# A change to a kernel

A Trainium2 kernel in raw Bass. Each change is traced through the code before it is run; then its result is given, and at the end why.

## The inputs

From the reference program:

~~~python
D_MODEL = 1024
BATCH = 1
SEQ = 1024
DEPTH = 1
DEC_BATCH = 8
DEC_SEQ = 16
PAST_LEN = 256
CHUNK = 64
D_RNN = D_MODEL
RNN_HEADS = 16
RNN_HEAD_DIM = D_RNN // RNN_HEADS
CONV_WIDTH = 4
RG_C = 8.0
D_SGU = D_MODEL
SGU_HEADS = 8
SGU_HEAD_DIM = D_SGU // SGU_HEADS
SGU_CHUNK = 128
D_FF = 2816
D_IN = 2 * D_RNN + 2 * D_SGU + 2 * D_MODEL
N_MOD = 9
EPS = 1e-6
kernel_name = 'hybrid_rglru_sgu_stream_step'
_drawn_inputs = setup_inputs
def setup_inputs(seed: int = 0) -> dict:
    key = jax.random.key(seed)
    ks = iter(jax.random.split(key, 48))
    def nrm(shape, scale):
        return jax.random.normal(next(ks), shape, jnp.float32) * scale
    L, D = DEPTH, D_MODEL
    inp = {}
    inp['x_prompt'] = nrm((BATCH, SEQ, D), 1.0)
    inp['x_sample'] = nrm((DEC_BATCH, DEC_SEQ, D), 1.0)
    inp['cache_conv'] = nrm((L, DEC_BATCH, CONV_WIDTH - 1, D_RNN), 1.0)
    inp['state_rglru'] = nrm((L, DEC_BATCH, D_RNN), 0.5)
    inp['c_prompt'] = nrm((BATCH, D), 1.0)
    inp['c_sample'] = nrm((DEC_BATCH, D), 1.0)
    inp['w_ada_final'] = nrm((D, 2 * D), 0.5 * D ** -0.5)
    inp['b_ada_final'] = nrm((2 * D,), 0.01)
    inp['g_final'] = 1.0 + nrm((D,), 0.02)
    inp['w_ada'] = nrm((L, D, N_MOD * D), 0.5 * D ** -0.5)
    inp['b_ada'] = nrm((L, N_MOD * D), 0.01)
    inp['g_ffn1'] = 1.0 + nrm((L, D), 0.02)
    inp['w_ffn1_gate'] = nrm((L, D, D_FF), D ** -0.5)
    inp['w_ffn1_up'] = nrm((L, D, D_FF), D ** -0.5)
    inp['w_ffn1_down'] = nrm((L, D_FF, D), D_FF ** -0.5)
    inp['g_mix'] = 1.0 + nrm((L, D), 0.02)
    inp['w_in'] = nrm((L, D, D_IN), D ** -0.5)
    inp['w_conv'] = nrm((L, CONV_WIDTH, D_RNN), CONV_WIDTH ** -0.5)
    inp['b_conv'] = nrm((L, D_RNN), 0.01)
    inp['w_rg_a'] = nrm((L, RNN_HEADS, RNN_HEAD_DIM, RNN_HEAD_DIM), RNN_HEAD_DIM ** -0.5)
    inp['b_rg_a'] = nrm((L, D_RNN), 0.01)
    inp['w_rg_x'] = nrm((L, RNN_HEADS, RNN_HEAD_DIM, RNN_HEAD_DIM), RNN_HEAD_DIM ** -0.5)
    inp['b_rg_x'] = nrm((L, D_RNN), 0.01)
    a_c = jax.random.uniform(next(ks), (L, D_RNN), jnp.float32, minval=0.9, maxval=0.999)
    s = a_c ** (1.0 / RG_C)
    inp['rg_lambda'] = jnp.log(s) - jnp.log1p(-s)
    inp['ln_v_g'] = 1.0 + nrm((L, D_SGU), 0.02)
    inp['ln_v_b'] = nrm((L, D_SGU), 0.01)
    inp['w_spatial'] = nrm((L, SGU_HEADS, SGU_CHUNK, SGU_CHUNK), SGU_CHUNK ** -0.5)
    inp['b_spatial'] = 1.0 + nrm((L, SGU_HEADS, SGU_CHUNK), 0.02)
    inp['w_out'] = nrm((L, D, D), D ** -0.5)
    inp['g_ffn2'] = 1.0 + nrm((L, D), 0.02)
    inp['w_ffn2_gate'] = nrm((L, D, D_FF), D ** -0.5)
    inp['w_ffn2_up'] = nrm((L, D, D_FF), D ** -0.5)
    inp['w_ffn2_down'] = nrm((L, D_FF, D), D_FF ** -0.5)
    return inp
def setup_inputs(seed=0):
    import zlib
    import numpy as np
    out = dict(_drawn_inputs(seed))
    spreads = {}
    factors = {'b_ada_final': 4.344,
     'g_final': 27.879,
     'g_ffn1': 8.0,
     'b_rg_a': 31.585,
     'b_rg_x': 8.0,
     'ln_v_g': 23.375,
     'ln_v_b': 45.931,
     'b_spatial': 198.806,
     'g_ffn2': 23.647}
    for name, (base, spread) in spreads.items():
        noise = np.random.default_rng([zlib.crc32(name.encode()), seed]).standard_normal(out[name].shape)
        drawn = base * np.exp(spread * noise) if base else spread * noise
        out[name] = __import__('jax').numpy.asarray(drawn.astype(out[name].dtype))
    for name, factor in factors.items():
        out[name] = (out[name] * factor).astype(out[name].dtype)
    return out
~~~

## The kernel

This version passes the check below. Parts that the changes do not touch are left out, as marked.

~~~python
import numpy as np
import concourse.bass as bass
from concourse import mybir
F32 = mybir.dt.float32
F32R = mybir.dt.float32r
ALU = mybir.AluOpType
ACT = mybir.ActivationFunctionType
ds = bass.ds
P = 128
D = 1024
KT = D // P
SEQ = 1024
NS, LS = 8, 16
NSEQ = 1 + NS
TOK = SEQ + NS * LS
CH = 384
NCH = TOK // CH
PC2 = SEQ - 2 * CH
NT = TOK // P
WS_AFTER = NT + 4
SPATIAL = -(-NT // 2)
S_BANKS = (6, 7, 0, 1, 2)
DFF = 2816
NF = DFF // P
GROUPS = NF // 2
TAPS = 4
HIST = TAPS - 1
EPS = 1e-6
FIRST = 3
FIRST_HALVES = [(1, 0), (1, 1), (0, 0), (0, 1), (2, 0), (2, 1)]
LATER = 11 - FIRST
UNIT = D
RING = 6
NADA = 11 * KT
HALF = D // 2
TAIL = NSEQ + HIST * NSEQ
U_FFN1 = 0
U_V = U_FFN1 + 6 * GROUPS
U_MIX = U_V + 8
U_OUT = U_MIX + 6 * KT
U_FFN2 = U_OUT + 8
U_END = U_FFN2 + 6 * GROUPS
SHIFT1, SCALE1, GATE1, SHIFTM, SCALEM, GATEM, SHIFT2, SCALE2, GATE2, SHIFTF, SCALEF = range(11)
V_G1, V_GM, V_G2, V_GF, V_BCONV, V_WCONV, V_BA, V_BX, V_LAM = 0, 8, 16, 24, 32, 40, 72, 80, 88
NVEC = 96
XW_IN = 2 * NT
XW_FFN1 = XW_IN + 24 * GROUPS
XW_OUT = XW_FFN1 + 24
XW_FFN2 = XW_OUT + 24 * GROUPS
def build(nc, ins, outs):
    cursor = [1152]
    def at(name, shape, dtype=F32, offset=None):
        size = 4 * int(np.prod(shape[1:]))
        if offset is None:
            offset = cursor[0]
            cursor[0] += -(-size // 32) * 32
        return nc.alloc_sbuf_tensor_at(name, shape, dtype, offset=offset, align_bytes=32)
# ... lines 58 to 64 left out
    blk = at("blk", [P, 3])
    epst = at("epst", [P, 8])
    tails = at("tails", [P, KT, TAIL])
    mv = at("mv", [P, NT, 2])
    vstd = at("vstd", [P, NT + 1])
    bnst = at("bnst", [P, NT, 2, 6])
    raw = at("raw", [P, 2, UNIT])
# ... lines 72 to 102 left out
    def over_ring(name, shape):
        offset = first[0]
        first[0] += 4 * int(np.prod(shape[1:]))
        assert first[0] <= xn_at
        return at(name, shape, offset=offset)
# ... lines 108 to 141 left out
    bank = [nc.alloc_psum_tensor(f"bank{i}", [P, 512], F32) for i in range(8)]
    x_dram = nc.dram_tensor("x_dram", [P, KT, TOK], F32).ap()
    vn_dram = nc.dram_tensor("vn_dram", [NT, P, D], F32).ap()
    merged_dram = nc.dram_tensor("merged_dram", [KT, P, TOK], F32).ap()
    rg_dram = nc.dram_tensor("rg_dram", [KT, P, 2 * P], F32).ap()
    def sem(name):
        return nc.alloc_semaphore(name)
# ... lines 149 to 189 left out
    act_evicted = sem("act_evicted")
    vstd_ready = sem("vstd_ready")
    ws_hi_ready = sem("ws_hi_ready")
    xc_hi_ready = sem("xc_hi_ready")
# ... lines 194 to 213 left out
    v_stats = sem("v_stats")
    v_moments = sem("v_moments")
    v_rstd = sem("v_rstd")
    v_centred = sem("v_centred")
# ... lines 218 to 240 left out
    def samples(ap):
        return ap.rearrange("p (b l) -> p b l", b=NS)
    def per_sample(v, k):
        return ada[:, v * KT + k, 1:NSEQ].unsqueeze(2).broadcast_to([P, NS, LS])
    def prompt_scalar(v, k):
        return ada[:, v * KT + k, 0:1]
    def split_hi(act, n, par, slot):
        act.wait_ge(raw_loaded[par], raw_count(n, par))
        nc.scalar.activation(w_hi[:, slot, :], raw[:, par, :], ACT.Copy).then_inc(w_hi_ready, 1)
    def split_lo(dve, n, par, slot):
        dve.wait_ge(w_hi_ready, n + 1)
        nc.vector.tensor_tensor(w_lo[:, slot, :], raw[:, par, :], w_hi[:, slot, :].bitcast(F32),
                                ALU.subtract).then_inc(w_lo_ready, 1)
    def raw_count(n, par):
        if isinstance(n, int):
            return 16 * (n // 2 + 1)
        return n * 8 + (16 - 8 * par)
    def product(pe, out, hi, lo, mov_hi, mov_lo, first, last):
        nc.tensor.matmul(out, hi, mov_hi, start=first, stop=False, skip_group_check=True)
        nc.tensor.matmul(out, hi, mov_lo, start=False, stop=False, skip_group_check=True)
        return nc.tensor.matmul(out, lo, mov_hi, start=False, stop=last, skip_group_check=True)
    def squares_order(i):
        if i == 2:
            return ([(c, k) for k in range(KT - 2) for c in range(NCH)]
                    + [(c, k) for c in range(NCH) for k in (KT - 2, KT - 1)])
        return [(c, k) for c in range(NCH) for k in range(KT)]
    def added(i, pos):
        return i * NCH * (KT - 1) + sum(k > 0 for _, k in squares_order(i)[:pos])
    def residual_written(i, c, k):
        if i == 0:
            return 6 * (c + 1)
        if i == 2:
            if k >= KT - 2:
                return XW_OUT - 6 + 2 * c + k % 2 + 1
            return XW_FFN1 + 6 * (k // 2) + 3 * (k % 2) + c + 1
        return (XW_FFN1 if i == 1 else XW_FFN2) - KT * (NCH - c) + k + 1
    def columns(w, col, width=P):
        return w.rearrange("(k p) n -> p k n", p=P)[:, :, ds(col, width)]
    def add_squares(pool, i):
        for pos, (c, k) in enumerate(squares_order(i)):
            if k == 0:
                continue
            pool.wait_ge(squared, i * NCH * KT + pos + 1)
            if added(i, pos):
                pool.wait_ge(acc_added, added(i, pos))
            nc.gpsimd.tensor_tensor(acc[:, c, :], acc[:, c, :], sq[:, pos % 3, :], ALU.add).then_inc(acc_added, 1)
    def tile_rows(sp, t):
        rows = ins["x_prompt"].rearrange("b (n s) d -> s (b n) d", s=P)
        prompt = min(3 * t + 3, NT - 1)
        sp.dma_start(xrow[:, 3 * t:prompt, :], rows[:, 3 * t:prompt, :]).then_inc(x_loaded[t], 16)
        if prompt < 3 * t + 3:
            sp.dma_start(xrow[:, NT - 1, :], ins["x_sample"].rearrange("b s d -> (b s) d")).then_inc(x_loaded[t], 16)
    def xr_samples(t):
        return t[:, HIST + SEQ:HIST + SEQ + NS * (HIST + LS)].rearrange("p (b l) -> p b l", b=NS)
    block = nc.Block()
    with block:
        @block.sync
        def _(sp):
            def unit(n, par, src, dst=None):
                if not isinstance(n, int) or n >= 2:
                    sp.wait_ge(w_lo_ready, n - 1)
                dst = raw[:, par, :] if dst is None else dst
                sp.dma_start(dst, src).then_inc(raw_loaded[par], 16)
            def wide(par):
                return raw[:, par, :].rearrange("p (k n) -> p k n", k=KT)
# ... lines 306 to 310 left out
            def ada_half(n):
                v, half = FIRST_HALVES[n]
                if n >= 4:
                    sp.wait_ge(ada_mm, n - 3)
                sp.dma_start(w_ada_sb[:, n % 4], columns(w_ada, v * D + half * HALF, HALF))\
                  .then_inc(ada_loaded[n % 4], 16)
            sp.wait_ge(x_loaded[1], 16)
# ... lines 318 to 336 left out
                    def units(*qs):
                        for q in qs:
                            f = (q // 2) % 2 if q < 4 else q - 4
                            if q >= 4:
                                unit(n + q, f, down[ds(col + f * P, P), :])
                            else:
                                unit(n + q, q % 2, columns((gate, up)[q % 2], col + f * P), wide(q % 2))
                    def pieces(*rs):
                        if ada_cols is None:
                            return
                        w, first, c0 = ada_cols
                        for r in rs:
                            sp.wait_ge(piece_lo_ready, g * 8 + r + 1)
                            src = w.rearrange("(k p) n -> p k n", p=P)[:, 2 * (r % 4):2 * (r % 4) + 2,
                                                                      ds((g - first) * D + c0 + (r // 4) * HALF, HALF)]
                            sp.dma_start(ada_raw[:, :].rearrange("p (k n) -> p k n", k=2), src)\
                              .then_inc(piece_loaded, 16)
                    return units, pieces
                def ahead(g, ada_cols=None):
                    units, _ = group(g + 1)
                    _, pieces = group(g, ada_cols)
                    pieces(0, 1)
                    units(0, 1)
                    pieces(2, 3, 4, 5)
                    units(2, 3)
                    pieces(6, 7)
                    units(4, 5)
# ... lines 364 to 377 left out
            for q in range(8):
                half, kp = divmod(q, 4)
                unit(U_V + q, q % 2, w_v[:, 2 * kp:2 * kp + 2, 3 * D + half * HALF:3 * D + (half + 1) * HALF],
                     raw[:, q % 2, :].rearrange("p (k n) -> p k n", k=2))
                if q == 5:
# ... lines 383 to 399 left out
            def mix_units(j):
                n = U_MIX + j * 6
                for q, sec in ((0, 0), (1, 1), (2, 2)):
                    unit(n + q, q % 2, columns(w_in, sec * D + j * P), wide(q % 2))
                if not isinstance(j, int) or j > 0:
                    sp.wait_ge(vn_lo_ready, j)
                sp.dma_start(v_in[:, :].rearrange("p (t c) -> p t c", t=NT),
                             vn_dram.rearrange("t p n -> p t n")[:, :, ds(j * P, P)]).then_inc(v_loaded, 16)
                unit(n + 3, 1, rg_dram.rearrange("k p n -> (k p) n")[ds(j * P, P), :], raw[:, 1, 0:2 * P])
                for q, sec in ((4, 4), (5, 5)):
                    unit(n + q, q % 2, columns(w_in, sec * D + j * P), wide(q % 2))
            def store_merged(j):
                sp.wait_ge(merged_ready, j + 1)
                sp.dma_start(merged_dram.rearrange("k p n -> (k p) n")[ds(j * P, P), :],
                             merged[:, :]).then_inc(spilled, 16)
# ... lines 415 to 419 left out
            def store_vn(b):
                sp.wait_ge(vn_ready, 3 * b + 3)
                sp.dma_start(vn_dram.rearrange("t p n -> p t n")[:, 3 * b:3 * b + 3, :], v_all[:, 3 * b:3 * b + 3, :])\
                  .then_inc(vn_stored[b], 16)
# ... lines 424 to 469 left out
        def _(pool):
            nc.gpsimd.memset(ident[:, :], 0.0).then_inc(const_step, 1)
            nc.gpsimd.memset(ones[:, :], 1.0).then_inc(const_step, 1)
            nc.gpsimd.memset(epst[:, 0:1], EPS).then_inc(const_step, 1)
            pool.wait_ge(const_step, 3)
            nc.gpsimd.affine_select(out=ident[:, :], in_=ident[:, :], compare_op=ALU.not_equal, fill=1.0,
# ... lines 476 to 490 left out
        def _(act):
# ... lines 492 to 509 left out
            def squares(i, lo, hi):
                for pos, (c, k) in list(enumerate(squares_order(i)))[lo:hi]:
                    act.wait_ge(x_written, residual_written(i, c, k))
                    if pos >= 3 and k > 0 and added(i, pos - 2) > 0:
                        act.wait_ge(acc_added, added(i, pos - 2))
                    dst = sq[:, pos % 3, :] if k > 0 else acc[:, c, :]
                    nc.scalar.activation(dst, x[:, k, c * CH:(c + 1) * CH], ACT.Square).then_inc(squared, 1)
            def root(i, c):
                act.wait_ge(sumsq_mm, i * NCH + c + 1)
                nc.scalar.activation(acc[:, c, :], bank[6 + c % 2][:, 0:CH], ACT.Sqrt,
                                     scale=1.0 / D, bias=epst[:, 0:1]).then_inc(std_ready, 1)
            def modulate(i, c, v_shift, v_scale, final=False, blocks=range(KT)):
                if final and c > 0:
                    act.wait_ge(y_turned, 6 * c)
                width = CH if c < NCH - 1 else PC2
                for k in blocks:
# ... lines 526 to 528 left out
                    op = nc.scalar.activation(dst, tbuf[:, k % 2, 0:width], ACT.Identity,
                                              scale=prompt_scalar(v_scale, k), bias=prompt_scalar(v_shift, k))
                    if final:
                        op.then_inc(xf_ready, 1)
# ... lines 533 to 539 left out
            def norm_in_tail(i, v_shift, v_scale, final=False):
                squares(i, 0, KT)
                squares(i, KT, 2 * KT)
                root(i, 0)
                modulate(i, 0, v_shift, v_scale, final)
                root(i, 1)
                squares(i, 2 * KT, 3 * KT)
                modulate(i, 1, v_shift, v_scale, final)
                root(i, 2)
                modulate(i, 2, v_shift, v_scale, final)
            def out_rows(c):
                for s in range(NCH):
                    t = NCH * c + s
                    act.wait_ge(y_turned, 2 * t + 1)
                    if t >= 2:
                        act.wait_ge(y_stored[t % 2], 16 * (t // 2))
                    nc.scalar.activation(yrow[:, t % 2, 0:HALF], bank[(2 * t) % RING][:, :], ACT.Copy)\
                      .then_inc(yrow_act, 1)
            def ffn(base, h0, with_ada):
                def group(g, ada_piece=False, tail=None):
                    def ahead_units(*qs):
                        for q in qs:
                            split_hi(act, g * 6 + (base + RING + q), q % 2, (base + q) % RING)
                    def piece(r):
                        if not ada_piece:
                            return
                        act.wait_ge(ada_mm, g * 8 + (2 * FIRST + r))
                        if r == 4 or r == 8:
                            nc.scalar.activation(ada_row[:, :], bank[6][0:2 * NSEQ, :], ACT.Copy)\
                              .then_inc(ada_row_ready, 1)
                        if r < 8:
                            act.wait_ge(piece_loaded, g * 128 + 16 * (r + 1))
                            nc.scalar.activation(ada_hi[:, :], ada_raw[:, :], ACT.Copy).then_inc(piece_hi_ready, 1)
                    for q in range(6):
                        f, c = divmod(q, NCH)
                        if q == 0:
                            piece(0)
                        act.wait_ge(gate_mm, g * 6 + (h0 + q + 1))
                        if q >= 2:
                            act.wait_ge(h_full, g * 6 + (h0 + q - 1))
                        nc.scalar.activation(silu[:, q % 2, :], bank[c][:, 0:CH], ACT.Silu).then_inc(silu_ready, 1)
                        act.wait_ge(h_full, g * 6 + (h0 + q + 1))
                        nc.scalar.activation(h_hi[:, f, c * CH:(c + 1) * CH], hfull[:, q % 2, :], ACT.Copy)\
                          .then_inc(h_hi_ready, 1)
                        if q == 2 and not (tail and tail[0] == 3):
                            ahead_units(0, 1)
                        if q >= 2:
                            piece(q - 1)
                    piece(5)
                    if not (tail and tail[0] == 3):
                        ahead_units(2, 3)
                    piece(6)
                    piece(7)
                    piece(8)
                    if tail:
                        norm_in_tail(*tail)
                    if not (tail and tail[0] == 3):
                        act.wait_ge(down_mm, g * 24 + (h0 * 4 + 24))
                        ahead_units(4, 5)
                if with_ada:
                    with act.Fori(0, LATER) as g:
                        group(g, ada_piece=True)
                    with act.Fori(LATER, GROUPS - 1) as g:
                        group(g)
                    group(GROUPS - 1, tail=(1, SHIFTM, SCALEM))
                else:
                    with act.Fori(0, GROUPS - 1) as g:
                        group(g)
                    group(GROUPS - 1, tail=(3, SHIFTF, SCALEF, True))
            def first_rows(n):
                act.wait_ge(ada_mm, n + 1)
                if n > 0:
                    act.wait_ge(ada_folded, n)
                nc.scalar.activation(ada_row[0:NSEQ, :], bank[3 + n % 2][0:NSEQ, :], ACT.Copy)\
                  .then_inc(ada_row_ready, 1)
            def first_splits(*ns):
                for n in ns:
                    split_hi(act, n, n % 2, n % RING)
            squares(0, 0, KT)
            act.wait_ge(rg_zeroed, 1)
            for g, name in enumerate(("w_rg_a", "w_rg_x")):
                for h in range(2):
                    src = ins[name].rearrange("o (k h) i j -> h i (o k) j", h=2)[h]
                    act.dma_start(rg_sb[64 * h:64 * h + 64, :, g, 64 * h:64 * h + 64], src).then_inc(rg_loaded, 16)
            act.wait_ge(sp_step, 1)
            nc.scalar.activation(spw[:, 1, :], spw[:, 0, :], ACT.Exp, scale=-1.0).then_inc(sp_exp, 1)
            squares(0, KT, 2 * KT)
            first_rows(0)
            squares(0, 2 * KT, 3 * KT)
            first_rows(1)
            root(0, 0)
            act.wait_ge(x_turned, XW_IN)
            first_splits(0, 1)
            first_rows(2)
            root(0, 1)
            first_splits(2, 3)
            first_rows(3)
            first_rows(4)
            root(0, 2)
            first_rows(5)
            first_splits(4, 5)
            act.wait_ge(mod_step, 1)
            act.wait_ge(ada_ready, 4)
            for c in range(NCH):
                modulate(0, c, SHIFT1, SCALE1)
            ffn(U_FFN1, 0, True)
            act.wait_ge(spilled, 16)
            act.wait_ge(xn_lo_ready, 2 * NCH * KT)
            for half in range(2):
                for t in range(NT):
                    m = half * NT + t
                    act.wait_ge(v_mm, m + 1)
                    nc.scalar.activation(v_all[:, t, half * HALF:(half + 1) * HALF], bank[m % RING][:, :],
                                         ACT.Gelu_apprx_tanh).then_inc(act_evicted, 1)
                    if half == 1 and t % 3 == 2:
                        b = t // 3
                        act.wait_ge(v_moments, t + 1)
                        nc.scalar.activation(vstd[:, 3 * b:3 * b + 3], mv[:, 3 * b:3 * b + 3, 1], ACT.Sqrt,
                                             bias=epst[:, 0:1]).then_inc(vstd_ready, 1)
                    if m == WS_AFTER:
                        for w in range(2):
                            for b in range(2):
                                act.wait_ge(ws_turned, 2 * w + b + 1)
                                nc.scalar.activation(
                                    ws_parts[:, w, 4 * b:4 * b + 4, 0, :],
                                    bank[6 + b][:, :].rearrange("p (h t) -> p h t", h=4), ACT.Copy)\
                                  .then_inc(ws_hi_ready, 1)
                for n in range(U_V + 6 + 4 * half, U_V + 10 + 4 * half):
                    split_hi(act, n, n % 2, n % RING)
            def mix(j):
                def evicts(m, dst, src_bank, func, **kw):
                    return nc.scalar.activation(dst, src_bank, func, **kw).then_inc(act_evicted, 1)
                def section(first, count):
                    act.wait_ge(mix_mm, j * 21 + (first + count))
                def ahead_unit(q):
                    n = j * 6 + (U_MIX + RING + q)
                    split_hi(act, n, q % 2, (U_MIX + q) % RING)
                act.wait_ge(xr_free, j + 2)
                for c in range(NCH):
                    section(c, 1)
                    if c < NCH - 1:
                        evicts(c, xr[:, HIST + c * CH:HIST + (c + 1) * CH], bank[c][:, 0:CH], ACT.Copy)
                    else:
                        nc.scalar.activation(xr[:, HIST + c * CH:HIST + SEQ], bank[c][:, 0:PC2], ACT.Copy)
                        evicts(c, xr_samples(xr)[:, :, HIST:HIST + LS], samples(bank[c][:, PC2:CH]), ACT.Copy)
                ahead_unit(0)
                section(3, 1)
                act.wait_ge(vn_stored[0], 16)
                evicts(3, gg[:, 0:CH], bank[3][:, 0:CH], ACT.Gelu_apprx_tanh)
                act.wait_ge(conv_step, j * 8 + 8)
                nc.scalar.activation(s_hi[:, :], xc[:, :], ACT.Copy).then_inc(xc_hi_ready, 1)
                for c in (1, 2):
                    section(3 + c, 1)
                    evicts(3 + c, gg[:, c * CH:(c + 1) * CH], bank[3 + c][:, 0:CH], ACT.Gelu_apprx_tanh)
                ahead_unit(1)
                for c in range(NCH):
                    section(6 + c, 1)
                    evicts(6 + c, ug[:, c * CH:(c + 1) * CH], bank[c][:, 0:CH], ACT.Gelu_apprx_tanh)
                ahead_unit(2)
                act.wait_ge(vn_stored[1], 16)
                for c in range(NCH):
                    cols = slice(c * CH, (c + 1) * CH)
                    section(9 + 2 * c, 1)
                    evicts(9, ww[:, cols], bank[(9 + 2 * c) % RING][:, 0:CH], ACT.Sigmoid,
                           bias=blk[:, 0:1])
                    section(10 + 2 * c, 1)
                    evicts(10, ii[:, cols], bank[(10 + 2 * c) % RING][:, 0:CH], ACT.Sigmoid,
                           bias=blk[:, 1:2])
                act.wait_ge(v_loaded, j * 16 + 16)
                nc.scalar.activation(s_hi[:, :], v_in[:, :], ACT.Copy).then_inc(vn_hi_ready, 1)
                act.wait_ge(act_evicted, j * 21 + (2 * NT + 15))
                nc.scalar.activation(ww[:, :], ww[:, :], ACT.Tanh, scale=blk[:, 2:3]).then_inc(w_ready, 1)
                act.wait_ge(w_ready, j + 1)
                act.wait_ge(vn_stored[2], 48)
                nc.scalar.activation(rt[:, :], ww[:, :], ACT.Sqrt, scale=4.0).then_inc(root_ready, 1)
                ahead_unit(3)
                for s in range(2):
                    for c in range(NCH):
                        section(15 + 3 * s + c, 1)
                        if s == 1:
                            act.wait_ge(gate_applied, j * 6 + (c + 1))
                        evicts(18 + 3 * s + c, sig[:, c, :], bank[3 + c][:, 0:CH], ACT.Sigmoid)
                    ahead_unit(4 + s)
# ... lines 723 to 728 left out
            for p in range(KT // 2 - 1):
                act.wait_ge(out_mm, p + 1)
                squares(2, 6 * p, 6 * p + 6)
                for n in (U_OUT + 2 * p + 6, U_OUT + 2 * p + 7):
                    split_hi(act, n, n % 2, n % RING)
            squares(2, 18, 20)
            root(2, 0)
# ... lines 736 to 740 left out
            for n in (U_OUT + 12, U_OUT + 13):
                act.wait_ge(out_mm, KT // 2 + 2)
                split_hi(act, n, n % 2, n % RING)
            root(2, 2)
            modulate(2, 1, SHIFT2, SCALE2)
# ... lines 746 to 748 left out
        def _(dve):
# ... lines 750 to 757 left out
            def x_in(t):
                for s in range(3):
                    for b in range(2):
                        dve.wait_ge(x_turned, 6 * t + 2 * s + b + 1)
                        tile = 3 * t + s
                        nc.vector.tensor_copy(
                            x[:, 4 * b:4 * b + 4, tile * P:(tile + 1) * P],
                            bank[2 * s + b][:, :].rearrange("p (k n) -> p k n", k=4)).then_inc(x_written, 1)
# ... lines 766 to 776 left out
            def step(ins_):
                steps[0] += 1
                ins_.then_inc(sp_step, 1)
            def after():
                dve.wait_ge(sp_step, steps[0])
# ... lines 782 to 806 left out
            def scale_gain(v):
                a = ada[:, v * KT:(v + 1) * KT, :]
                g = vecT[:, gains[v]:gains[v] + KT]
                nc.vector.scalar_tensor_tensor(a, a, 1.0, g.unsqueeze(2).broadcast_to([P, KT, NSEQ]),
                                               ALU.add, ALU.mult).then_inc(mod_step, 1)
            def first_half(n):
                v, half = FIRST_HALVES[n]
                dve.wait_ge(ada_folded, n + 1)
                blocks = slice(v * KT + 4 * half, v * KT + 4 * half + 4)
                nc.vector.tensor_tensor(
                    ada[:, blocks, :],
                    bank[n % 3][:, 0:4 * NSEQ].rearrange("p (k n) -> p k n", k=4),
                    badaT[:, blocks].unsqueeze(2).broadcast_to([P, 4, NSEQ]), ALU.add).then_inc(ada_ready, 1)
            def reciprocal(i, c):
                dve.wait_ge(std_ready, i * NCH + c + 1)
                nc.vector.reciprocal(acc[:, c, :], acc[:, c, :]).then_inc(rstd_ready, 1)
            def modulate(i, c, k, v_shift, v_scale, final=False):
                cols = slice(c * CH, (c + 1) * CH)
                n = (i * NCH + c) * KT + k
                if k < KT:
# ... lines 827 to 833 left out
                    nc.vector.tensor_tensor(tbuf[:, k % 2, :], x[:, k, cols], acc[:, c, :], ALU.mult)\
                      .then_inc(t_ready, 1)
                if k > 0 and not final:
                    dve.wait_ge(xn_hi_ready, n)
                    dve.wait_ge(full_ready, n)
# ... lines 839 to 856 left out
            def modulate_chunk(i, c, *vs):
                for k in range(KT + 1):
                    modulate(i, c, k, *vs)
                if len(vs) == 3:
                    out_rows(c)
            def out_rows(c):
                for s in range(NCH):
                    t = NCH * c + s
                    dve.wait_ge(y_turned, 2 * t + 2)
                    if t >= 2:
                        dve.wait_ge(y_stored[t % 2], 16 * (t // 2))
                    nc.vector.tensor_copy(yrow[:, t % 2, HALF:D], bank[(2 * t + 1) % RING][:, :])\
                      .then_inc(yrow_dve, 1)
# ... lines 870 to 882 left out
            def ffn(base, h0, xw0, tmp0, v_gate, with_ada):
                def group(g, ada_piece=False, tail=None):
                    ahead = not (tail and tail[0] == 3)
                    def ahead_units(*qs):
                        if ahead:
                            for q in qs:
                                split_lo(dve, g * 6 + (base + RING + q), q % 2, (base + q) % RING)
                    def piece(r):
                        if ada_piece:
                            dve.wait_ge(piece_hi_ready, g * 8 + r + 1)
                            nc.vector.tensor_tensor(ada_lo[:, :], ada_raw[:, :], ada_hi[:, :].bitcast(F32),
                                                    ALU.subtract).then_inc(piece_lo_ready, 1)
                    def vector_half(half):
                        if ada_piece:
                            dve.wait_ge(ada_folded, g * 2 + (2 * FIRST + half + 1))
                            o = g * KT + (FIRST * KT + 4 * half)
                            nc.vector.tensor_tensor(
                                ada[:, ds(o, 4), :],
                                bank[7][:, half * 4 * NSEQ:(half + 1) * 4 * NSEQ].rearrange("p (k n) -> p k n", k=4),
                                badaT[:, ds(o, 4)].unsqueeze(2).broadcast_to([P, 4, NSEQ]), ALU.add)\
                              .then_inc(ada_ready, 1)
# ... lines 904 to 924 left out
                    for c in range(NCH):
                        for o in range(KT):
# ... lines 927 to 931 left out
                            if m == 9:
                                vector_half(0)
                            if tail and c == NCH - 1 and o >= 2:
                                if o == 2:
                                    reciprocal(tail[0], 0)
# ... lines 937 to 967 left out
            def state_rows():
                for b in range(2):
                    dve.wait_ge(rows_turned, 3 + b)
                    nc.vector.tensor_copy(tailrow[:, b * HALF:(b + 1) * HALF], bank[b][0:TAIL, :])\
                      .then_inc(tail_ready, 1)
# ... lines 973 to 979 left out
            def first_splits(*ns):
                for n in ns:
                    split_lo(dve, n, n % 2, n % RING)
            first_splits(0, 1)
            first_half(2)
            reciprocal(0, 1)
            first_splits(2, 3)
            first_half(3)
            first_half(4)
            reciprocal(0, 2)
            first_half(5)
            first_splits(4, 5)
            dve.wait_ge(mod_step, 1)
            dve.wait_ge(rg_stored, 16)
            for c in range(NCH):
                modulate_chunk(0, c, SHIFT1, SCALE1)
            dve.wait_ge(ada_ready, 2 * FIRST)
            dve.wait_ge(xn_lo_ready, NCH * KT)
            ffn(U_FFN1, 0, XW_IN, 0, GATE1, True)
            def normalise_v(b):
                tiles = range(3 * b, 3 * b + 3)
                dve.wait_ge(v_stats, NT + 3 * b + 3)
                for t in tiles:
                    nc.vector.bn_aggr(mv[:, t, :], bnst[:, t, :, :]).then_inc(v_moments, 1)
                dve.wait_ge(vstd_ready, b + 1)
                nc.vector.reciprocal(vstd[:, 3 * b:3 * b + 3], vstd[:, 3 * b:3 * b + 3]).then_inc(v_rstd, 1)
                dve.wait_ge(v_rstd, b + 1)
                for t in tiles:
                    nc.vector.tensor_scalar(v_all[:, t, :], v_all[:, t, :], mv[:, t, 0:1], vstd[:, t:t + 1],
                                            ALU.subtract, ALU.mult).then_inc(v_centred, 1)
                for t in tiles:
                    dve.wait_ge(v_centred, t + 1)
                    nc.vector.tensor_tensor(v_all[:, t, :], v_all[:, t, :], lng[:, :], ALU.mult).then_inc(v_scaled, 1)
                for t in tiles:
                    dve.wait_ge(v_scaled, t + 1)
                    nc.vector.tensor_tensor(v_all[:, t, :], v_all[:, t, :], lnb[:, :], ALU.add).then_inc(vn_ready, 1)
            for half in range(2):
                if half == 1:
                    dve.wait_ge(ws_loaded, 16 * (4 + NS))
                for t in range(NT):
                    dve.wait_ge(act_evicted, half * NT + t + 1)
                    nc.vector.bn_stats(bnst[:, t, half, :], v_all[:, t, half * HALF:(half + 1) * HALF])\
                      .then_inc(v_stats, 1)
                    if half * NT + t == WS_AFTER:
                        for w in range(2):
                            for b in range(2):
                                dve.wait_ge(ws_hi_ready, 2 * w + b + 1)
                                nc.vector.tensor_tensor(
                                    ws_parts[:, w, 4 * b:4 * b + 4, 1, :],
                                    bank[6 + b][:, :].rearrange("p (h t) -> p h t", h=4),
                                    ws_parts[:, w, 4 * b:4 * b + 4, 0, :].bitcast(F32),
                                    ALU.subtract).then_inc(ws_lo_ready, 1)
                    if half == 1 and t in (2, 5):
                        normalise_v(t // 3)
                if half == 0:
                    for n in range(U_V + 6, U_V + 10):
                        split_lo(dve, n, n % 2, n % RING)
            normalise_v(2)
            for n in range(U_V + 10, U_V + 14):
                split_lo(dve, n, n % 2, n % RING)
            dve.wait_ge(ws_lo_ready, 4)
            nc.vector.memset(vstd[:, NT:NT + 1], 0.0).then_inc(s_evicted, SPATIAL)
            dve.wait_ge(vn_ready, NT)
            nc.vector.memset(xr[:, 0:HIST], 0.0).then_inc(xr_free, 1)
            def mix(j):
                def ahead_unit(q):
                    split_lo(dve, j * 6 + (U_MIX + RING + q), q % 2, (U_MIX + q) % RING)
                xs = xr_samples(xr)
                nc.vector.tensor_copy(blk[:, :], vecT[:, V_BA:V_BA + 3 * KT].rearrange(
                    "p (v k) -> p v k", k=KT)[:, :, ds(j, 1)].rearrange("p v o -> p (v o)"))
                nc.vector.tensor_copy(xs[:, :, 0:HIST],
                                      histT[:, ds(j, 1), 0:NS * HIST].rearrange("p o (b w) -> p (o b) w", b=NS))\
                  .then_inc(xr_free, 1)
                dve.wait_ge(act_evicted, j * 21 + (2 * NT + NCH))
                dve.wait_ge(xr_free, j + 2)
                for w in range(TAPS):
                    tap = vecT[:, ds(j + (V_WCONV + w * KT), 1)]
                    if w > 0:
                        dve.wait_ge(conv_step, j * 8 + 2 * w)
                    pairs = ((xc[:, 0:SEQ], xr[:, w:w + SEQ]), (samples(xc[:, SEQ:TOK]), xs[:, :, w:w + LS]))
                    for dst, src in pairs:
                        if w == 0:
                            nc.vector.tensor_scalar(dst, src, tap, vecT[:, ds(j + V_BCONV, 1)],
                                                    ALU.mult, ALU.add).then_inc(conv_step, 1)
                        else:
                            nc.vector.scalar_tensor_tensor(dst, src, tap, dst, ALU.mult, ALU.add)\
                              .then_inc(conv_step, 1)
                tail = tails[:, ds(j, 1), :].rearrange("p o n -> p (o n)")
                nc.vector.tensor_copy(tail[:, NSEQ:NSEQ + HIST], xr[:, SEQ:SEQ + HIST])
                nc.vector.tensor_copy(tail[:, NSEQ + HIST:TAIL].rearrange("p (b w) -> p b w", b=NS),
                                      xs[:, :, LS:LS + HIST])
                ahead_unit(0)
                dve.wait_ge(xc_hi_ready, j + 1)
                nc.vector.tensor_tensor(s_lo[:, :], xc[:, :], s_hi[:, :].bitcast(F32), ALU.subtract)\
                  .then_inc(xc_lo_ready, 1)
                ahead_unit(1)
                ahead_unit(2)
                dve.wait_ge(vn_hi_ready, j + 1)
                nc.vector.tensor_tensor(s_lo[:, :], v_in[:, :], s_hi[:, :].bitcast(F32), ALU.subtract)\
                  .then_inc(vn_lo_ready, 1)
                dve.wait_ge(w_ready, j + 1)
                nc.vector.tensor_scalar(qn[:, :], ww[:, :], 1.0, -1.0, ALU.add, ALU.mult).then_inc(lru_step, 1)
                L = lambda k: dve.wait_ge(lru_step, j * 9 + k)
                L(1)
                nc.vector.reciprocal(qn[:, :], qn[:, :]).then_inc(lru_step, 1)
                nc.vector.tensor_tensor(ii[:, :], ii[:, :], xc[:, :], ALU.mult).then_inc(lru_step, 1)
                bias = bsb[:, ds(j, 1), :]
                for b in range(SPATIAL):
                    dve.wait_ge(s_mm, j * SPATIAL + (b + 1))
                    tiles = min(2, NT - 2 * b)
                    parts = bank[S_BANKS[b]][:, 0:tiles * 2 * P].rearrange("p (t a l) -> p t a l", t=tiles, a=2)
                    slot = sb[:, b % 2, 0:tiles * P].rearrange("p (t l) -> p t l", t=tiles)
                    if b < SPATIAL - 1:
                        nc.vector.tensor_tensor(slot, parts[:, :, 1, :], bias.broadcast_to([P, tiles, P]),
                                                ALU.add).then_inc(s_step, 1)
                    else:
                        nc.vector.tensor_tensor(samples(sb[:, b % 2, 0:P]), samples(parts[:, 0, 1, :]),
                                                bias[:, :, 0:LS].broadcast_to([P, NS, LS]), ALU.add)\
                          .then_inc(s_step, 1)
                    dve.wait_ge(s_step, j * SPATIAL + (b + 1))
# ... lines 1100 to 1149 left out
            for p in range(KT // 2 - 1):
# ... lines 1151 to 1154 left out
                for n in (U_OUT + 2 * p + 6, U_OUT + 2 * p + 7):
                    split_lo(dve, n, n % 2, n % RING)
            def last_pair(c):
                dve.wait_ge(out_mm, KT // 2 + c)
                for o in range(2):
                    add_gated(bank[3 * o + c], GATEM, KT - 2 + o, c, KT * GROUPS + KT - 2 + o + 1, o)
# ... lines 1161 to 1170 left out
            for n in (U_OUT + 12, U_OUT + 13):
                split_lo(dve, n, n % 2, n % RING)
            reciprocal(2, 2)
            dve.wait_ge(x_written, XW_OUT)
# ... lines 1175 to 1179 left out
        def _(pe):
# ... lines 1181 to 1186 left out
            def x_turn(t):
                pe.wait_ge(x_loaded[t], 16 * (1 + t // 2))
                for s in range(3):
                    for b in range(2):
                        if t > 0:
                            pe.wait_ge(x_written, 6 * (t - 1) + 2 * s + b + 1)
                        for k in range(4):
                            last = nc.tensor.transpose(bank[2 * s + b][:, k * P:(k + 1) * P],
                                                       xrow[:, 3 * t + s, (4 * b + k) * P:(4 * b + k + 1) * P],
                                                       ident[:, :])
                        last.then_inc(x_turned, 1)
# ... lines 1198 to 1207 left out
            def first_half(n):
                pe.wait_ge(ada_loaded[n % 4], 16 * (n // 4 + 1))
                if n >= 2:
                    pe.wait_ge(ada_row_ready, n - 1)
                for k in range(KT):
                    last = nc.tensor.matmul(bank[3 + n % 2][0:NSEQ, :], cT[:, k, 0:NSEQ], w_ada_sb[:, n % 4, k, :],
                                            start=k == 0, stop=k == KT - 1)
                last.then_inc(ada_mm, 1)
            def first_turn(n):
                pe.wait_ge(ada_row_ready, n + 1)
                if n >= 3:
                    pe.wait_ge(ada_ready, n - 2)
                for b in range(4):
                    last = nc.tensor.transpose(bank[n % 3][:, b * NSEQ:(b + 1) * NSEQ], ada_row[0:NSEQ, b * P:(b + 1) * P],
                                               ident[0:NSEQ, 0:NSEQ])
                last.then_inc(ada_folded, 1)
            def sums(i, c):
                pos = max(p for p, (cc, _) in enumerate(squares_order(i)) if cc == c)
                pe.wait_ge(acc_added, added(i, pos + 1))
                if c == 2:
                    pe.wait_ge(std_ready, i * NCH + 1)
                nc.tensor.matmul(bank[6 + c % 2][:, 0:CH], ones[:, :], acc[:, c, :], start=True, stop=True)\
                  .then_inc(sumsq_mm, 1)
# ... lines 1231 to 1247 left out
            def column_job(out, slot, cols, mov_hi, mov_lo):
                for k in range(KT):
                    last = product(pe, out, w_hi[:, slot, k * P:(k + 1) * P], w_lo[:, slot, k * P:(k + 1) * P],
                                   mov_hi[:, k, cols], mov_lo[:, k, cols], k == 0, k == KT - 1)
                return last
            def ffn(i, base, h0, xw0, with_ada):
                def group(g, ada_piece=False, first=False, tail=None):
                    n = g * 6 + base
                    def piece(r):
# ... lines 1257 to 1259 left out
                        for kk in range(2):
                            for part in (ada_hi, ada_lo):
                                k = 2 * (r % 4) + kk
                                last = nc.tensor.matmul(bank[6][0:2 * NSEQ, :], c_parts[:, k, :],
                                                        part[:, kk * HALF:(kk + 1) * HALF],
                                                        start=k == 0 and part is ada_hi,
                                                        stop=k == KT - 1 and part is ada_lo,
                                                        skip_group_check=True)
                        last.then_inc(ada_mm, 1)
                    def fold_half(half):
                        if not ada_piece:
                            return
                        pe.wait_ge(ada_row_ready, g * 2 + (2 * FIRST + half + 1))
                        for b in range(4):
                            o = (4 * half + b) * NSEQ
                            last = nc.tensor.matmul(bank[7][:, o:o + NSEQ], ada_row[:, b * P:(b + 1) * P], fold[:, :],
                                                    start=True, stop=True)
                        last.then_inc(ada_folded, 1)
# ... lines 1278 to 1295 left out
                    for c in range(NCH):
                        pe.wait_ge(h_lo_ready, g * 6 + (h0 + NCH + c + 1))
                        for o in range(KT):
# ... lines 1299 to 1314 left out
                            if m == 7:
                                fold_half(0)
                            if tail is not None and c == NCH - 1 and o == 1:
                                sums(tail, 0)
                    fold_half(1)
# ... lines 1320 to 1332 left out
            ffn(0, U_FFN1, 0, XW_IN, True)
            for half in range(2):
                for t in range(NT):
                    m = half * NT + t
                    pe.wait_ge(xn_lo_ready, (NCH + t // NCH + 1) * KT)
                    if m >= RING:
# ... lines 1339 to 1342 left out
                    for k in range(KT):
                        n = U_V + 4 * half + k // 2
                        if t == 0 and k % 2 == 0:
                            pe.wait_ge(w_lo_ready, n + 1)
                        w = slice((k % 2) * HALF, (k % 2 + 1) * HALF)
# ... lines 1348 to 1363 left out
            def mix(j):
                def free(m):
                    if m < 3:
                        pe.wait_ge(s_evicted, j * SPATIAL + (m + 3))
                    else:
                        pe.wait_ge(act_evicted, j * 21 + (2 * NT - 5 + m))
                def section(m, q):
                    pe.wait_ge(w_lo_ready, j * 6 + (U_MIX + q + 1))
                    for c in range(NCH):
                        free(m + c)
                        column_job(bank[(m + c) % RING][:, 0:CH], (U_MIX + q) % RING,
                                   slice(c * CH, (c + 1) * CH), xn_hi, xn_lo).then_inc(mix_mm, 1)
                section(0, 0)
                section(3, 1)
                section(6, 2)
                pe.wait_ge(w_lo_ready, j * 6 + (U_MIX + 4))
                pe.wait_ge(xc_lo_ready, j + 1)
                slot = (U_MIX + 3) % RING
                for c in range(NCH):
                    cols = slice(c * CH, (c + 1) * CH)
                    for g in range(2):
                        m = 9 + 2 * c + g
                        free(m)
                        w = slice(g * P, (g + 1) * P)
                        product(pe, bank[m % RING][:, 0:CH], w_hi[:, slot, w], w_lo[:, slot, w], s_hi[:, cols],
                                s_lo[:, cols], True, True).then_inc(mix_mm, 1)
                section(15, 4)
                pe.wait_ge(vn_lo_ready, j + 1)
                for b in range(SPATIAL):
                    if b < 2:
                        pe.wait_ge(s_evicted, j * SPATIAL + (b + 1))
                    else:
                        free(16 + b)
                    for t in range(2 * b, min(2 * b + 2, NT)):
                        cols = slice(t * P, (t + 1) * P)
                        w = ws_parts[:, int(t == NT - 1), ds(j, 1), :, :].rearrange("p o a t -> p (o a t)")
                        out = bank[S_BANKS[b]][:, (t % 2) * 2 * P:(t % 2 + 1) * 2 * P]
                        nc.tensor.matmul(out, s_hi[:, cols], w, start=True, stop=False, skip_group_check=True)
                        last = nc.tensor.matmul(out, s_lo[:, cols], w, start=False, stop=True,
                                                skip_group_check=True)
                    last.then_inc(s_mm, 1)
                section(21, 5)
# ... lines 1406 to 1409 left out
            for p in range(KT // 2 - 1):
                pe.wait_ge(w_lo_ready, U_OUT + 2 * p + 2)
                for k in range(KT):
                    pe.wait_ge(m_lo_ready, k + 1)
                    for o in range(2):
                        slot = (U_OUT + 2 * p + o) % RING
                        rows = slice(k * P, (k + 1) * P)
                        for c in range(NCH):
                            if p > 0 and k == 0:
                                pe.wait_ge(x_written, XW_FFN1 + 6 * (p - 1) + 3 * o + c + 1)
                            cols = slice(c * CH, (c + 1) * CH)
# ... lines 1421 to 1424 left out
            for c in range(NCH):
                for o in range(2):
                    pe.wait_ge(x_written, XW_OUT - 12 + 3 * o + c + 1)
                    last = column_job(bank[3 * o + c][:, 0:CH], (U_OUT + KT - 2 + o) % RING,
                                      slice(c * CH, (c + 1) * CH), xn_hi, xn_lo)
                    if c == 1 and o == 0:
                        sums(2, 0)
                last.then_inc(out_mm, 1)
# ... lines 1433 to 1460 left out
_OUTS = (("y_prompt", (1, SEQ, D)), ("y_sample", (NS, LS, D)), ("conv_prompt", (1, 1, HIST, D)),
         ("rglru_prompt", (1, 1, D)), ("sgu_v_prompt", (1, 1, P, D)), ("conv_sample", (1, NS, HIST, D)),
         ("rglru_sample", (1, NS, D)), ("sgu_v_sample", (1, NS, LS, D)))
def kernel(**inputs):
# ... lines 1465 to 1468 left out
    for name, a in inputs.items():
        arrays[f"in_{name}"] = np.ascontiguousarray(a)
        ins[name] = nc.dram_tensor(f"in_{name}", a.shape, F32, kind="ExternalInput").ap()
    for name, shape in _OUTS:
        outs[name] = nc.dram_tensor(f"out_{name}", shape, F32, kind="ExternalOutput").ap()
# ... lines 1474 to 1477 left out
~~~

## The check

Each version is built for the chip and then run in the instruction-level simulator with its race detector on. The run must end, and the outputs must be finite and agree with the reference within bounds. A version can fail by a data race, a semaphore race, a deadlock, NaN or inf, wrong values, a read of memory that it has not written, or a refusal by the build. The simulator fills memory that was never written with NaN and refuses most reads of bytes that still belong to an earlier tile. The race detector takes semaphore waits and drains, with what follows from them, as order. Queue order serves between TensorE's matmuls and transposes, except in the row-tile case below; on another engine it does not order a compute instruction's write after an earlier compute instruction's read, whatever the distance. It also counts as data races, when nothing orders them, two engines on one PSUM bank and 32-partition quadrant, reads included; two matmuls from different row tiles of one tiling mode into one bank and quadrant; and two Pool instructions in which different Q7 cores both read or both write the same 16 partitions, the cores being counted from each operand's start partition. A wait on an engine's compute instruction covers its earlier compute instructions. Most reads of SBUF or PSUM bytes last written under another tensor's name are refused, padding included.

## Change 1, to the kernel above

~~~diff
--- before.py
+++ after.py
@@ -645,17 +645,18 @@
             ffn(U_FFN1, 0, True)
             act.wait_ge(spilled, 16)
             act.wait_ge(xn_lo_ready, 2 * NCH * KT)
+            def v_deviation(b):
+                act.wait_ge(v_moments, 3 * b + 3)
+                nc.scalar.activation(vstd[:, 3 * b:3 * b + 3], mv[:, 3 * b:3 * b + 3, 1], ACT.Sqrt,
+                                     bias=epst[:, 0:1]).then_inc(vstd_ready, 1)
             for half in range(2):
                 for t in range(NT):
                     m = half * NT + t
                     act.wait_ge(v_mm, m + 1)
                     nc.scalar.activation(v_all[:, t, half * HALF:(half + 1) * HALF], bank[m % RING][:, :],
                                          ACT.Gelu_apprx_tanh).then_inc(act_evicted, 1)
-                    if half == 1 and t % 3 == 2:
-                        b = t // 3
-                        act.wait_ge(v_moments, t + 1)
-                        nc.scalar.activation(vstd[:, 3 * b:3 * b + 3], mv[:, 3 * b:3 * b + 3, 1], ACT.Sqrt,
-                                             bias=epst[:, 0:1]).then_inc(vstd_ready, 1)
+                    if half == 1 and t in (2, 5):
+                        v_deviation(t // 3)
                     if m == WS_AFTER:
                         for w in range(2):
                             for b in range(2):
@@ -664,8 +665,13 @@
                                     ws_parts[:, w, 4 * b:4 * b + 4, 0, :],
                                     bank[6 + b][:, :].rearrange("p (h t) -> p h t", h=4), ACT.Copy)\
                                   .then_inc(ws_hi_ready, 1)
-                for n in range(U_V + 6 + 4 * half, U_V + 10 + 4 * half):
-                    split_hi(act, n, n % 2, n % RING)
+                if half == 0:
+                    for n in range(U_V + 6, U_V + 10):
+                        split_hi(act, n, n % 2, n % RING)
+            for n in range(U_V + 10, U_V + 14):
+                if n == U_V + 12:
+                    v_deviation(2)
+                split_hi(act, n, n % 2, n % RING)
             def mix(j):
                 def evicts(m, dst, src_bank, func, **kw):
                     return nc.scalar.activation(dst, src_bank, func, **kw).then_inc(act_evicted, 1)
@@ -1034,11 +1040,13 @@
                 if half == 0:
                     for n in range(U_V + 6, U_V + 10):
                         split_lo(dve, n, n % 2, n % RING)
-            normalise_v(2)
-            for n in range(U_V + 10, U_V + 14):
-                split_lo(dve, n, n % 2, n % RING)
             dve.wait_ge(ws_lo_ready, 4)
             nc.vector.memset(vstd[:, NT:NT + 1], 0.0).then_inc(s_evicted, SPATIAL)
+            for n in range(U_V + 10, U_V + 12):
+                split_lo(dve, n, n % 2, n % RING)
+            normalise_v(2)
+            for n in range(U_V + 12, U_V + 14):
+                split_lo(dve, n, n % 2, n % RING)
             dve.wait_ge(vn_ready, NT)
             nc.vector.memset(xr[:, 0:HIST], 0.0).then_inc(xr_free, 1)
             def mix(j):
~~~

### Trace

1. The diff, in order.
 - ACT, first hunk: adds `v_deviation(b)`, with a wait on `v_moments`, a read of `mv[:, 3b:3b+3, 1]`, a write of `vstd[:, 3b:3b+3]` and an increment of `vstd_ready`. The inline copy goes, and the in-loop call remains for t = 2 and 5 of half 1.
 - ACT, second hunk: splits U_V+6..9 stay at the end of half 0. Splits U_V+10..13 follow the loop, with `v_deviation(2)` between +11 and +13, just before +12.
 - DVE hunk: the wait `ws_lo_ready` 4 and the memset of `vstd[:, 9:10]`, which increments `s_evicted` by 5, move ahead of `normalise_v(2)`. Splits U_V+10 and +11 move ahead too, while +12 and +13 stay behind it.

2. Constants. NT = 1152/128 = 9, NF = 22, GROUPS = 11. U_V = 66, U_MIX = 74 and SPATIAL = 5. The moved units are 76, 77, 78 and 79. Their ring slots are 4, 5, 0, 1 and their raw parities 0, 1, 0, 1.

3. Does `v_deviation` wait for the same count? The old code waited for `t + 1` with t = 2, 5, 8, giving 3, 6, 9. The new one waits for `3 * b + 3` with b = 0, 1, 2, giving 3, 6, 9. The order b = 0, 1, 2 is kept, so `vstd_ready` reaches 1, 2, 3 as DVE's `vstd_ready, b + 1` expects. Operands are SBUF fp32 as before, and `epst` has long been in use.

4. ACT and DVE against each other. After the loop ACT runs hi(76), hi(77), deviation(2), hi(78), hi(79). DVE runs lo(76), lo(77), bn_aggr for tiles 6..8, the wait on `vstd_ready` 3, and later lo(78), lo(79).
 - lo(76) waits `w_hi_ready` 77 and lo(77) waits 78. ACT gives both without needing DVE, provided the raw data is there.
 - deviation(2) waits `v_moments` 9. DVE reaches those three `bn_aggr` after lo(77), whose partner ACT has already issued.
 - DVE's `vstd_ready` 3 follows. No cycle exists between these two queues.

5. Does the SP queue close a cycle? `unit(n, ...)` waits `w_lo_ready, n - 1`.
 - Unit 76 needs 75, which lo(74) gives at the end of half 0. Unit 77 needs 76, which lo(75) gives at the same place. Both fit the two raw buffers before half 1 ends.
 - Unit 78 needs 77, from lo(76), and unit 79 needs 78, from lo(77). Both now precede `normalise_v(2)`, so nothing later is required.

6. Is unit 77 perhaps issued behind `store_vn(2)`? That store waits `vn_ready, 3 * b + 3` = 9, given only by `normalise_v(2)`, now behind lo(77). If SP issued 77 behind that store, this would be a hang: lo(77) needs hi(77), which needs `raw_loaded[1]`, which needs SP to pass `vn_ready` 9.
 - The body of `mix_units` places the `v_in` load before `unit(n + 3, ...)`. For j = 0 that load needs a completed store of all `vn_dram` tiles.
 - The first mix units cannot come from that body after the stores. Units 74 and 75 are split at the end of half 0, before any `normalise_v`. Nor can they come from it before the stores, since `v_in` would then be read from DRAM unordered.
 - The j = 0 units are therefore issued by separate lines, and those are left out (415 to 419 or 424 to 469). The printed lines do not put 77 behind the store, nor rule it out. The cut between 77 and 78 matches the two raw buffers: 76 and 77 can be resident without any further split. This point remains the residual risk.

7. Early `s_evicted`: which banks does it free? In PE's mix, `free(0..2)` for j = 0 waits 3, 4, 5 and guards banks 0, 1, 2. Spatial jobs wait 1 and 2 for banks 6 and 7.
 - Last V users of banks 0, 1, 2 are m = 12, 13, 14, read by ACT. DVE has waited `act_evicted, half * NT + t + 1` = 18 in its final loop trip, before the memset. ACT's reads are therefore done, and the memset's increment carries that to PE.
 - Banks 6 and 7 held the turned spatial weights. ACT's copies are covered by `ws_hi_ready` 4 and DVE's own subtractions by `ws_lo_ready` 4, which moved with the memset.
 - Bank 3 is guarded separately: `free(3)` waits `act_evicted` 16, and m = 15 is the sixteenth eviction. Bank 4 has 17 and bank 5 has 18. `normalise_v(2)` reads no PSUM. The early release is ordered.

8. The memset's own bytes. It writes column 9 of `vstd`, whose shape is [P, 10]. ACT writes columns 6..8 and DVE's reciprocal touches 6..8. The byte ranges are 36..39 and 24..35, so they are disjoint.

9. Slot reuse by the earlier lo(76) and lo(77). Slots 4 and 5 last held units 70 and 71, the weights of half 1. ACT waited `v_mm` 18 before hi(76), and DVE waited `act_evicted` 18 before lo(76), an ACT increment after `v_mm` 18. PE's reads are complete for both operands. Slots 0 and 1 held 72 and 73. In the V phase `n = U_V + 4 * half + k // 2` gives 70..73 in half 1, so the same waits cover slots 0 and 1.

10. Does an early mix on PE touch data still needed by `normalise_v(2)`? Sections 0, 3 and 6 read `w_hi`, `w_lo` and `xn`, and write banks. They write no SBUF, because PE's only write path is PSUM, as the Trainium skill's PSUM page states. Section 6 uses unit 76 and waits `w_lo_ready` 77.
 - ACT's first mix eviction writes `xr` after `xr_free` 2. DVE gives that only after `vn_ready` 9 and the later copies, and those lines did not move.
 - Gates use unit 77 with `w_lo_ready` 78 and also `xc_lo_ready`, so nothing there runs against unfinished gate inputs.

11. Same-engine hazards on DVE. Inside `normalise_v`, aggregation reads `bnst` after `v_stats` 18. The reciprocal waits `vstd_ready` 3, and ACT's root waited `v_moments` 9. The tensor_scalar waits `v_rstd` 3. All semaphores remain inside the helper. The splits write only `w_lo` and read raw, which SP reloads after `w_lo_ready`. Raw parity 0 receives 78 after lo(76), and that split waited on hi(76), so both readers are finished. Parity 1 receives 79 after lo(77), similarly.

12. Semaphore monotony. `w_hi_ready` and `w_lo_ready` each still have one incrementing engine and increase in unit order. `s_evicted` receives its seed of 5 from DVE before all mix evictions, as before. No memory is newly allocated, and values are computed from the same operands.

13. Weighing. No printed line yields a race or a changed value. The riskiest new dependency is lo(77) ahead of `normalise_v(2)` while SP's issue of unit 77 is unseen. `w_lo_ready` 76 allows that load early. The riskiest memory release is `s_evicted`, closed by DVE's wait for `act_evicted` 18 and by `ws_lo_ready` 4. The forecast is a pass, with a hang through SP's order as the main alternative.

Verdict before the run: it passes the check (chance of passing: 77 in 100).

### Result

The version passed the check.

## Why change 1 passed

A near version deadlocked:

~~~text
DeadlockException: Deadlock detected!
simulate(): machine quiescent with 22 timeline(s) still parked — deadlock:
  core 0 I-1662: parked on SemWait { wait: SyncWait { sync_type: semaphore, id: 182, ant_name: Some("v_moments"), wait_mode: sem_ge_imm, wait_value: Some(9), wait_reg: None }, receive_overhead_ns: 8 }
  core 0 I-3550: parked on SemWait { wait: SyncWait { sync_type: semaphore, id: 146, ant_name: Some("w_hi_ready"), wait_mode: sem_ge_imm, wait_value: Some(77), wait_reg: None }, receive_overhead_ns: 7 }
[cut]
~~~

From that version to this one:

~~~diff
--- before.py
+++ after.py
@@ -646,4 +646,8 @@
             act.wait_ge(spilled, 16)
             act.wait_ge(xn_lo_ready, 2 * NCH * KT)
+            def v_deviation(b):
+                act.wait_ge(v_moments, 3 * b + 3)
+                nc.scalar.activation(vstd[:, 3 * b:3 * b + 3], mv[:, 3 * b:3 * b + 3, 1], ACT.Sqrt,
+                                     bias=epst[:, 0:1]).then_inc(vstd_ready, 1)
             for half in range(2):
                 for t in range(NT):
@@ -652,9 +656,6 @@
                     nc.scalar.activation(v_all[:, t, half * HALF:(half + 1) * HALF], bank[m % RING][:, :],
                                          ACT.Gelu_apprx_tanh).then_inc(act_evicted, 1)
-                    if half == 1 and t % 3 == 2:
-                        b = t // 3
-                        act.wait_ge(v_moments, t + 1)
-                        nc.scalar.activation(vstd[:, 3 * b:3 * b + 3], mv[:, 3 * b:3 * b + 3, 1], ACT.Sqrt,
-                                             bias=epst[:, 0:1]).then_inc(vstd_ready, 1)
+                    if half == 1 and t in (2, 5):
+                        v_deviation(t // 3)
                     if m == WS_AFTER:
                         for w in range(2):
@@ -665,6 +666,11 @@
                                     bank[6 + b][:, :].rearrange("p (h t) -> p h t", h=4), ACT.Copy)\
                                   .then_inc(ws_hi_ready, 1)
-                for n in range(U_V + 6 + 4 * half, U_V + 10 + 4 * half):
-                    split_hi(act, n, n % 2, n % RING)
+                if half == 0:
+                    for n in range(U_V + 6, U_V + 10):
+                        split_hi(act, n, n % 2, n % RING)
+            for n in range(U_V + 10, U_V + 14):
+                if n == U_V + 12:
+                    v_deviation(2)
+                split_hi(act, n, n % 2, n % RING)
             def mix(j):
                 def evicts(m, dst, src_bank, func, **kw):
~~~

The fragile place is the handshake between ACT and DVE after the V loop. DVE now runs `split_lo` for units 76 and 77 before `normalise_v(2)`, so its last three `bn_aggr` come after a wait for `w_hi_ready` 77. ACT must therefore issue `split_hi` for 76 and 77 before it waits for `v_moments` 9. The loop's `if half == 1 and t in (2, 5):` and the later `if n == U_V + 12:` before `v_deviation(2)` ensure that.

The near version kept `act.wait_ge(v_moments, t + 1)` at t = 8 inside the loop, ahead of the splits. Its message shows one wait for `v_moments` 9 (I-1662) and one for `w_hi_ready` 77 (I-3550). It does not name the engines, but the code gives those waits to ACT and DVE. Each increment lay behind the other engine's wait.

The old inline wait also stands in the original kernel. There DVE called `normalise_v(2)` before splitting unit 76, so `v_moments` reached 9 without unit 76.

The deciding rule comes from the code: each engine's block issues its waits in order, and a wait blocks the increments behind it. The early `s_evicted` seed is safe too: DVE has already waited for `act_evicted` 18, and `dve.wait_ge(ws_lo_ready, 4)` moved with the memset.

On a chip. No chip run of this version is shown, and a pass in the simulator leaves that open.

The trace in hindsight. The forecast was right. Step 4 decided it: both queues were interleaved, and `v_moments` 9 was found reachable because ACT has already issued the split of unit 77. That is the order which the near version lacked. Step 6 rested on left-out lines for where SP issues unit 77. The pass settles that doubt: if that load stood behind the store waiting for `vn_ready` 9, the run could not have ended. Steps 7 and 9 also closed the early bank release and the slot reuse with printed waits.

To carry over. When work shared by two engines is reordered on one queue, list the waits and increments of both queues in order, and check that each increment stands ahead of any wait that depends on it, including waits left inside a loop's last trip.
